# A change to a kernel

A Trainium2 kernel in Tile. Each change is traced through the code before it is run; then its result is given, and at the end why.

## The inputs

From the reference program:

~~~python
D_MODEL = 2048
BATCH = 1
SEQ = 512
DEPTH = 1
CHUNK = 64
D_MIX = D_MODEL
D_LRU = D_MIX // 2
D_POOL = D_MIX - D_LRU
LRU_HEADS = 16
LRU_HEAD_DIM = D_LRU // LRU_HEADS
CONV_WIDTH = 4
LRU_C = 8.0
POOL_WINDOWS = (2, 4, 8, 16)
POOL_GROUPS = len(POOL_WINDOWS)
POOL_GROUP_DIM = D_POOL // POOL_GROUPS
D_FF = ((8 * D_MODEL + 3 * 256 - 1) // (3 * 256)) * 256
N_MOD = 6
EPS = 1e-6
kernel_name = "hybrid_rglru_pool_swiglu_adaln"
_drawn_inputs = setup_inputs
def setup_inputs(seed: int = 0) -> dict:
    key = jax.random.key(seed)
    ks = jax.random.split(key, 24)
    f32 = jnp.float32
    nrm = lambda k, shape, s: jax.random.normal(k, shape, f32) * s
    a0 = jax.random.uniform(ks[12], (DEPTH, D_LRU), f32, 0.9, 0.999)
    s0 = a0 ** (1.0 / LRU_C)
    lam = jnp.log(s0) - jnp.log1p(-s0)
    return {
        "x": nrm(ks[0], (BATCH, SEQ, D_MODEL), 1.0),
        "c": nrm(ks[1], (BATCH, D_MODEL), 1.0),
        "w_ada": nrm(ks[2], (DEPTH, D_MODEL, N_MOD * D_MODEL), 0.5 * D_MODEL ** -0.5),
        "b_ada": nrm(ks[3], (DEPTH, N_MOD * D_MODEL), 0.02),
        "g_norm_mix": 1.0 + nrm(ks[4], (DEPTH, D_MODEL), 0.05),
        "w_in": nrm(ks[5], (DEPTH, D_MODEL, 2 * D_LRU + D_POOL), D_MODEL ** -0.5),
        "w_conv": nrm(ks[6], (DEPTH, CONV_WIDTH, D_LRU), CONV_WIDTH ** -0.5),
        "b_conv": nrm(ks[7], (DEPTH, D_LRU), 0.02),
        "w_rg_a": nrm(ks[8], (DEPTH, LRU_HEADS, LRU_HEAD_DIM, LRU_HEAD_DIM), LRU_HEAD_DIM ** -0.5),
        "b_rg_a": nrm(ks[9], (DEPTH, D_LRU), 0.02),
        "w_rg_i": nrm(ks[10], (DEPTH, LRU_HEADS, LRU_HEAD_DIM, LRU_HEAD_DIM), LRU_HEAD_DIM ** -0.5),
        "b_rg_i": nrm(ks[11], (DEPTH, D_LRU), 0.02),
        "lru_lambda": lam,
        "w_pool": nrm(ks[13], (DEPTH, POOL_GROUPS, POOL_GROUP_DIM, POOL_GROUP_DIM), POOL_GROUP_DIM ** -0.5),
        "ls_pool": 1.0 + nrm(ks[14], (DEPTH, POOL_GROUPS, POOL_GROUP_DIM), 0.1),
        "w_out": nrm(ks[15], (DEPTH, D_MIX, D_MODEL), D_MIX ** -0.5),
        "g_norm_ffn": 1.0 + nrm(ks[16], (DEPTH, D_MODEL), 0.05),
        "w_ffn_gate": nrm(ks[17], (DEPTH, D_MODEL, D_FF), D_MODEL ** -0.5),
        "w_ffn_up": nrm(ks[18], (DEPTH, D_MODEL, D_FF), D_MODEL ** -0.5),
        "w_ffn_down": nrm(ks[19], (DEPTH, D_FF, D_MODEL), D_FF ** -0.5),
        "g_norm_final": 1.0 + nrm(ks[20], (D_MODEL,), 0.05),
    }
def setup_inputs(seed=0):
    import zlib
    import numpy as np
    out = dict(_drawn_inputs(seed))
    spreads = {}
    factors = {'g_norm_mix': 3.609,
     'b_conv': 4.122,
     'b_rg_a': 25.373,
     'b_rg_i': 8.0,
     'ls_pool': 2.951,
     'g_norm_ffn': 3.991}
    for name, (base, spread) in spreads.items():
        noise = np.random.default_rng([zlib.crc32(name.encode()), seed]).standard_normal(out[name].shape)
        drawn = base * np.exp(spread * noise) if base else spread * noise
        out[name] = __import__('jax').numpy.asarray(drawn.astype(out[name].dtype))
    for name, factor in factors.items():
        out[name] = (out[name] * factor).astype(out[name].dtype)
    return out
~~~

## The kernel

This version passes the check below. Lines that stand in the diff are not repeated here, as marked.

~~~python
from collections import deque
from contextlib import ExitStack
import concourse.bass as bass
import concourse.tile as tile
from concourse import mybir
from concourse._compat import with_exitstack
from concourse.masks import make_identity
F32 = mybir.dt.float32
F32R = mybir.dt.float32r
I32 = mybir.dt.int32
AF = mybir.ActivationFunctionType
ALU = mybir.AluOpType
P = 128
D = 2048
T = 512
NT = T // P
KD = D // P
DL = D // 2
NL = DL // P
HD = 64
DFF = 5632
KF = DFF // P
CW = 4
EPS = 1e-6
WINDOWS = (2, 4, 8, 16)
PADW = 16
GELU_C0 = 0.7978845608028654
# ... lines 28 to 33 stand in the diff
RATE_B = 2.0
RATE_C = 2.6
RATE_D = 1.5
FFN_BLOCKS = (6, 6, 6, 6, 6, 6, 6, 2)
@with_exitstack
def hybrid_trunk(ctx: ExitStack, tc: tile.TileContext, a: dict, out: bass.AP):
    nc = tc.nc
    ctx.enter_context(nc.allow_non_contiguous_dma(reason="parameter rows"))
# ... lines 42 to 47 stand in the diff
    def padded():
        return pool.tile([P, PADW + T], F32, tag="blk", bufs=70, name=f"b{next(ids)}")
    def stage(tag, bufs, n0, n1, dt=F32):
# ... lines 51 to 59 stand in the diff
        return t
    def split_into(src, hi, lo):
        nc.scalar.activation(out=hi, in_=src, func=AF.Copy)
        nc.vector.tensor_tensor(out=lo, in0=src, in1=hi.bitcast(F32), op=ALU.subtract)
    def weights(src, n0, n1):
        raw = load(src, n0, n1)
        hi = stage("hi", 4, n0, n1, F32R)
        lo = stage("lo", 4, n0, n1, F32R)
        split_into(raw, hi, lo)
        return hi, lo
    def mm3(ps, l, r, start, stop):
        nc.tensor.matmul(ps, l[0], r[0], start=start, stop=False)
        nc.tensor.matmul(ps, l[0], r[1], start=False, stop=False)
        nc.tensor.matmul(ps, l[1], r[0], start=False, stop=stop)
    def split_new(src):
        hi, lo = blk(F32R), blk(F32R)
        split_into(src, hi, lo)
        return hi, lo
    ident = const.tile([P, P], F32, name="ident")
    make_identity(nc, ident)
    ones = const.tile([P, P], F32, name="ones")
    nc.vector.memset(ones, 1.0)
    ones_r = const.tile([P, P], F32R, name="ones_r")
# ... lines 83 to 94 stand in the diff
    nc.gpsimd.dma_start(out=rows_b[40:48, :], in_=a["b_rg_a"][0].rearrange("(r p) -> r p", p=P))
# ... lines 96 to 109 stand in the diff
        def col(tag):
            return const.tile([P, NT], F32, tag="rs_" + tag, bufs=4, name=f"rs{tag}{next(ids)}")[:, 0:n]
        v, s, r, q, r2 = (col(x) for x in "vsrqo")
        nc.vector.reduce_sum(out=v, in_=ss, axis=mybir.AxisListType.X)
        nc.vector.tensor_scalar(out=v, in0=v, scalar1=1.0 / D, scalar2=EPS, op0=ALU.mult, op1=ALU.add)
        nc.scalar.activation(out=s, in_=v, func=AF.Sqrt)
        nc.vector.reciprocal(out=r, in_=s)
        nc.vector.tensor_tensor(out=q, in0=r, in1=r, op=ALU.mult)
        nc.vector.tensor_tensor(out=q, in0=q, in1=v, op=ALU.mult)
        nc.vector.tensor_scalar(out=q, in0=q, scalar1=-0.5, scalar2=1.5, op0=ALU.mult, op1=ALU.add)
        nc.vector.tensor_tensor(out=r2, in0=q, in1=r, op=ALU.mult)
        return r2
    x2 = a["x"][0]
    xs = [[None] * 4 for _ in range(NT)]
    ss1 = const.tile([P, NT, 4], F32, name="ss1")
    for t in range(NT):
        for q in range(4):
            xt = blk()
            nc.sync.dma_start(out=xt, in_=x2[t * P:(t + 1) * P, q * 512:(q + 1) * 512])
            xs[t][q] = xt
            junk = blk()
            nc.scalar.activation(out=junk, in_=xt, func=AF.Square, accum_out=ss1[:, t, q:q + 1])
    rstd1 = rstd_from(ss1, NT)
    def scale_x(q):
        for t in range(NT):
            nc.vector.tensor_scalar(out=xs[t][q], in0=xs[t][q], scalar1=rstd1[:, t:t + 1], scalar2=None, op0=ALU.mult)
    w_ada = a["w_ada"][0].rearrange("(ko p) (s n) -> p ko s n", p=P, s=6)
    sh = [const.tile([P, KD], F32, name=f"sh{i}") for i in range(2)]
    gs = [const.tile([P, KD], F32, name=f"gs{i}") for i in range(2)]
    def ada_fma(acc, w, k):
        col = c_act[:, k:k + 1]
        acc = acc[k % 2]
        if k < 2:
            nc.vector.tensor_scalar(out=acc, in0=w, scalar1=col, scalar2=None, op0=ALU.mult)
        else:
            nc.vector.scalar_tensor_tensor(out=acc, in0=w, scalar=col, in1=acc, op0=ALU.mult, op1=ALU.add)
    def ada_columns(which, k0, nk, delay=0):
        ncols = nk * P
        acc = [blk()[:, 0:2 * ncols] for _ in range(2)]
        nko = 512 // ncols
        for ko in range(0, KD, nko):
            w = stage("raw", 6, nko, 2 * ncols)
            for i in range(2):
                nc.sync.dma_start(out=w[:, :, i * ncols:(i + 1) * ncols],
                                  in_=w_ada[:, ko:ko + nko, 3 * which + i, k0 * P:k0 * P + ncols])
            for i in range(nko):
                ada_fma(acc, w[:, i, :], ko + i)
# ... lines 157 to 163 stand in the diff
        b0 = which * 32
        g = gs[which][:, k0:k0 + nk]
        nc.vector.tensor_tensor(out=g, in0=ps[:, nk:2 * nk], in1=cols_a[:, b0 + 16 + k0:b0 + 16 + k0 + nk], op=ALU.add)
        gn = cols_a[:, 64 + 16 * which + k0:64 + 16 * which + k0 + nk]
        nc.vector.scalar_tensor_tensor(out=g, in0=g, scalar=1.0, in1=gn, op0=ALU.add, op1=ALU.mult)
        nc.vector.tensor_tensor(out=sh[which][:, k0:k0 + nk], in0=ps[:, 0:nk], in1=cols_a[:, b0 + k0:b0 + k0 + nk], op=ALU.add)
    def ada_rows(which, q, dst, delay=0):
        acc, bias = [blk(), blk()], blk()
        col = (which * 3 + 2) * D + q * 512
        nc.sync.dma_start(out=bias, in_=a["b_ada"][:, col:col + 512].broadcast_to([P, 512]))
        for ko in range(0, KD, 2):
            w = load(w_ada[:, ko:ko + 2, 3 * which + 2, q * 512:(q + 1) * 512], 2, 512)
            for i in range(2):
                ada_fma(acc, w[:, i, :], ko + i)
            yield
        nc.gpsimd.tensor_tensor(out=acc[0], in0=acc[0], in1=acc[1], op=ALU.add)
        yield
# ... lines 181 to 187 stand in the diff
        nc.vector.tensor_tensor(out=dst[q], in0=ps, in1=bias, op=ALU.add)
    side = deque()
    credit = [0.0]
    def tick(rate):
        credit[0] += rate
        while credit[0] >= 1.0:
            credit[0] -= 1.0
            while side:
                if next(side[0], side) is not side:
                    break
                side.popleft()
    def finish_side():
        while side:
# ... lines 201 to 210 stand in the diff
        nc.scalar.activation(out=full, in_=ps, func=AF.Identity, scale=gs[0][:, k:k + 1], bias=sh[0][:, k:k + 1])
        split_into(full, hi, lo)
        h[k] = (hi, lo)
# ... lines 214 to 234 stand in the diff
                    else:
                        pd = padded()
                        nc.gpsimd.memset(pd[:, 0:PADW], 0.0)
                        proj[n] = pd
                    nc.scalar.activation(out=proj[n][:, -T:], in_=ps, func=AF.Copy)
# ... lines 240 to 246 stand in the diff
    starts = [sum(ADA_CHUNKS[:i]) for i in range(len(ADA_CHUNKS))]
    first = ada_columns(0, 0, ADA_CHUNKS[0], 1)
    for _ in range(KD // 4 + 1):
        next(first)
    param_columns(rows_a, cols_a, 96)
    scale_x(0)
    for _ in first:
# ... lines 254 to 269 stand in the diff
    def lru_conv(j):
        xr = proj.pop(j)
        cv = blk()
        nc.scalar.activation(out=cv, in_=xr, func=AF.Identity, scale=cols_b[:, 24 + j:25 + j], bias=cols_b[:, 32 + j:33 + j])
        for s in (1, 2, 3):
            r = (3 - s) * 8 + j
            nc.vector.scalar_tensor_tensor(out=cv[:, s:], in0=xr[:, 0:T - s], scalar=cols_b[:, r:r + 1], in1=cv[:, s:],
                                           op0=ALU.mult, op1=ALU.add)
        return cv, split_new(cv)
    def lru_gates(j, cv, parts):
        gates = []
        for g in range(2):
            ps = mmps()
            wh, wl = bd[g][j // 4]
            mm3(ps, (wh[:, j % 4, :], wl[:, j % 4, :]), parts, True, True)
            gt = blk()
            nc.scalar.activation(out=gt, in_=ps, func=AF.Sigmoid, bias=cols_b[:, 40 + 8 * g + j:41 + 8 * g + j])
            gates.append(gt)
        nc.gpsimd.tensor_tensor(out=cv, in0=cv, in1=gates[1], op=ALU.mult)
        return gates[0], cv
    def lru_decay(j, r, cv):
        dec = blk()
        nc.scalar.activation(out=dec, in_=r, func=AF.Exp, scale=spn[:, j:j + 1])
        nc.scalar.activation(out=r, in_=r, func=AF.Tanh, scale=sp[:, j:j + 1])
        nc.vector.scalar_tensor_tensor(out=cv, in0=dec, scalar=1.0, in1=cv, op0=ALU.add, op1=ALU.mult)
        return dec, r, cv
    def lru_scan(j, dec, u, cv):
        nc.scalar.activation(out=u, in_=u, func=AF.Sqrt, bias=tiny)
        nc.vector.tensor_tensor(out=cv, in0=cv, in1=u, op=ALU.mult)
        nc.vector.tensor_tensor_scan(out=u, data0=dec, data1=cv, initial=0.0, op0=ALU.mult, op1=ALU.add)
        return u
    def gelu_in(j, ps):
        gr, t1 = blk(), blk()
        nc.scalar.activation(out=gr, in_=ps, func=AF.Copy, scale=0.5)
        nc.scalar.activation(out=t1, in_=ps, func=AF.Square)
        nc.gpsimd.tensor_scalar(out=t1, in0=t1, scalar1=2.0 * GELU_C1, scalar2=2.0 * GELU_C0, op0=ALU.mult, op1=ALU.add)
        nc.gpsimd.tensor_tensor(out=t1, in0=t1, in1=gr, op=ALU.mult)
        return gr, t1
    def lru_out(j, hr, gr, t1):
        nc.scalar.activation(out=t1, in_=t1, func=AF.Tanh)
        nc.gpsimd.tensor_tensor(out=gr, in0=gr, in1=hr, op=ALU.mult)
        nc.vector.scalar_tensor_tensor(out=gr, in0=t1, scalar=1.0, in1=gr, op0=ALU.add, op1=ALU.mult)
        yt[j] = split_new(gr)
    w_pool = a["w_pool"][0]
    inv = const.tile([P, PADW], F32, name="inv")
    for i in range(PADW):
        nc.gpsimd.memset(inv[:, i:i + 1], 1.0 / (i + 1))
    def pool_sums(g, j):
        w = WINDOWS[g]
        cur, sft = proj[16 + 2 * g + j], 1
        while sft < w:
            nxt = padded()
            lo = 2 * sft - 1
            nc.gpsimd.tensor_tensor(out=nxt[:, lo:], in0=cur[:, lo:], in1=cur[:, lo - sft:PADW + T - sft], op=ALU.add)
            cur, sft = nxt, 2 * sft
        return cur
    def pool_mean(g, j, cur):
        w = WINDOWS[g]
        xp = proj.pop(16 + 2 * g + j)
        o = blk()
        nc.vector.scalar_tensor_tensor(out=o, in0=cur[:, PADW:], scalar=1.0 / w, in1=xp[:, PADW:], op0=ALU.mult, op1=ALU.subtract)
        nc.vector.tensor_tensor(out=o[:, 0:w - 1], in0=cur[:, PADW:PADW + w - 1], in1=inv[:, 0:w - 1], op=ALU.mult)
        nc.vector.tensor_tensor(out=o[:, 0:w - 1], in0=o[:, 0:w - 1], in1=xp[:, PADW:PADW + w - 1], op=ALU.subtract)
        return split_new(o)
    def pool_map(g, pooled):
        wh, wl = weights(w_pool[g].rearrange("(ko p) n -> p ko n", p=P), 2, 256)
        for j in range(2):
            ps = mmps()
            for k in range(2):
                mm3(ps, (wh[:, k, j * P:(j + 1) * P], wl[:, k, j * P:(j + 1) * P]), pooled[k], k == 0, k == 1)
            col = cols_b[:, 64 + 2 * g + j:65 + 2 * g + j]
            hi, lo = blk(F32R), blk(F32R)
            nc.scalar.activation(out=hi, in_=ps, func=AF.Copy, scale=col)
            nc.vector.scalar_tensor_tensor(out=lo, in0=ps, scalar=col, in1=hi.bitcast(F32), op0=ALU.mult, op1=ALU.subtract)
            yt[NL + 2 * g + j] = (hi, lo)
    gt1 = [None] * 4
    for q in range(4):
        side.append(ada_rows(0, q, gt1, 2))
    for k0 in range(0, KD, 2):
        side.append(ada_columns(1, k0, 2, 2))
    def small(tag, dt=F32):
        return const.tile([P, NL], dt, tag="sm_" + tag, bufs=1, name=f"sm_{tag}{next(ids)}")
    sp = small("sp")
    lam = cols_b[:, 56:64]
    zc, kk, r, pl, e2 = small("z"), small("k"), small("r"), small("p"), small("e", I32)
    ts, stt, tt = nc.vector.tensor_scalar, nc.vector.scalar_tensor_tensor, nc.vector.tensor_tensor
    stt(out=zc, in0=lam, scalar=-1.0, in1=lam, op0=ALU.mult, op1=ALU.min)
    ts(out=zc, in0=zc, scalar1=-87.0, scalar2=None, op0=ALU.max)
    magic = 12582912.0
    ts(out=kk, in0=zc, scalar1=1.4426950408889634, scalar2=magic, op0=ALU.mult, op1=ALU.add)
    ts(out=kk, in0=kk, scalar1=-magic, scalar2=None, op0=ALU.add)
    stt(out=r, in0=kk, scalar=-0.693359375, in1=zc, op0=ALU.mult, op1=ALU.add)
    stt(out=r, in0=kk, scalar=2.12194440e-4, in1=r, op0=ALU.mult, op1=ALU.add)
    ts(out=pl, in0=r, scalar1=1.0 / 5040, scalar2=None, op0=ALU.mult)
    for cf in (1.0 / 720, 1.0 / 120, 1.0 / 24, 1.0 / 6, 0.5, 1.0):
        stt(out=pl, in0=pl, scalar=cf, in1=r, op0=ALU.add, op1=ALU.mult)
    ts(out=e2, in0=kk, scalar1=127.0, scalar2=8388608.0, op0=ALU.add, op1=ALU.mult)
    y = small("y")
    stt(out=y, in0=pl, scalar=1.0, in1=e2.bitcast(F32), op0=ALU.add, op1=ALU.mult)
    ts(out=r, in0=y, scalar1=2.0, scalar2=None, op0=ALU.add)
    nc.vector.reciprocal(out=r, in_=r)
    tt(out=y, in0=y, in1=r, op=ALU.mult)
    tt(out=r, in0=y, in1=y, op=ALU.mult)
    ts(out=pl, in0=r, scalar1=1.0 / 17, scalar2=None, op0=ALU.mult)
    for n in (15, 13, 11, 9, 7, 5, 3):
        stt(out=pl, in0=pl, scalar=1.0 / n, in1=r, op0=ALU.add, op1=ALU.mult)
    stt(out=pl, in0=pl, scalar=1.0, in1=y, op0=ALU.add, op1=ALU.mult)
    ts(out=zc, in0=lam, scalar1=-1.0, scalar2=0.0, op0=ALU.mult, op1=ALU.max)
    stt(out=sp, in0=pl, scalar=2.0, in1=zc, op0=ALU.mult, op1=ALU.add)
    spn = small("spn")
    ts(out=spn, in0=sp, scalar1=-8.0, scalar2=None, op0=ALU.mult)
    ts(out=sp, in0=sp, scalar1=4.0, scalar2=None, op0=ALU.mult)
    bd = []
    for name in ("w_rg_a", "w_rg_i"):
        raw = stage("raw", 6, NL, P)
        nc.gpsimd.memset(raw, 0.0)
        src = a[name][0].rearrange("(r two) i j -> two i r j", two=2)
        nc.sync.dma_start(out=raw[0:HD, :, 0:HD], in_=src[0])
        nc.sync.dma_start(out=raw[HD:P, :, HD:P], in_=src[1])
        halves = []
        for i in range(2):
            hi, lo = (blk(F32R).rearrange("p (a b) -> p a b", a=4) for _ in range(2))
            split_into(raw[:, 4 * i:4 * i + 4, :], hi, lo)
            halves.append((hi, lo))
        bd.append(halves)
    gstart = 0
    late = []
    for ci, (c0, nk) in enumerate(zip(starts, ADA_CHUNKS)):
        nx = starts[ci + 1] if ci + 1 < len(starts) else None
        if nx is not None:
            side.append(ada_columns(0, nx, ADA_CHUNKS[ci + 1]))
        jobs = []
        n0 = 0
        while n0 < HELD:
            m = min(8 // nk, HELD - n0)
            jobs.append(held_job(c0, nk, n0, m))
            n0 += m
        if c0 + nk in GROUP_ENDS:
            gk = c0 + nk - gstart
            gj = []
            for base, cnt in ((HELD, NL - HELD), (22, 2), (20, 2), (18, 2), (16, 2)):
                n0 = base
                while n0 < base + cnt:
                    m = min(max(1, 8 // gk), base + cnt - n0)
                    gj.append(group_job(gstart, gk, n0, m))
                    n0 += m
            if nx is None:
                late = gj
            else:
                jobs = merge(jobs, gj)
            gstart = c0 + nk
# ... lines 421 to 428 stand in the diff
                    for k in range(nx, nx + ADA_CHUNKS[ci + 1]):
# ... lines 430 to 436 stand in the diff
                for k in range(nx, nx + ADA_CHUNKS[ci + 1]):
                    if k % 4 == 0:
                        scale_x(k // 4)
                    make_h(k)
# ... lines 441 to 456 stand in the diff
        gate[j] = lru_gates(j, *conv.pop(j))
    def do_decay(j):
        dec[j] = lru_decay(j, *gate.pop(j))
    def do_scan(j):
        hr[j] = lru_scan(j, *dec.pop(j))
    def do_out(j):
        lru_out(j, hr.pop(j), *gl.pop(j))
    def do_sums(g):
        pm[g] = [pool_sums(g, j) for j in range(2)]
    def do_means(g):
# ... lines 467 to 546 stand in the diff
    gt2 = [None] * 4
# ... lines 548 to 598 stand in the diff
                    ps = mmps()
                    for k in range(2):
                        fk = f[k]
                        mm3(ps, (fk[0][:, t * P:(t + 1) * P], fk[1][:, t * P:(t + 1) * P]), (ws[q][0][:, k, :], ws[q][1][:, k, :]),
                            k == 0, k == 1)
                    tmp = blk()
                    nc.vector.tensor_tensor(out=tmp, in0=ps, in1=gt2[q], op=ALU.mult)
                    nc.vector.tensor_tensor(out=x1[t][q], in0=x1[t][q], in1=tmp, op=ALU.add)
                    nc.scalar.activation(out=tmp, in_=x1[t][q], func=AF.Square, accum_out=ss[:, 0, q:q + 1])
                r = rstd_from(ss, 1)
                for q in range(4):
                    o = x1[t][q]
                    nc.vector.scalar_tensor_tensor(out=o, in0=o, scalar=r, in1=gfin[q], op0=ALU.mult, op1=ALU.mult)
                    nc.sync.dma_start(out=out[t * P:(t + 1) * P, q * 512:(q + 1) * 512], in_=o)
        f0 += nb
_INS = ["x", "c", "w_ada", "b_ada", "g_norm_mix", "w_in", "w_conv", "b_conv", "w_rg_a", "b_rg_a", "w_rg_i", "b_rg_i",
        "lru_lambda", "w_pool", "ls_pool", "w_out", "g_norm_ffn", "w_ffn_gate", "w_ffn_up", "w_ffn_down", "g_norm_final"]
def kernel(**inputs):
    import numpy as _np
    import concourse.bacc as _bacc
    from concourse.bass_utils import run_bass_kernel_spmd as _run
    nc = _bacc.Bacc("TRN2", target_bir_lowering=False, num_devices=1)
    arrays, args = {}, {}
    for name in _INS:
        v = _np.ascontiguousarray(inputs[name])
        arrays[f"in_{name}"] = v
        args[name] = nc.dram_tensor(f"in_{name}", v.shape, mybir.dt.from_np(v.dtype), kind="ExternalInput").ap()
    o = nc.dram_tensor("out_0", (T, D), F32, kind="ExternalOutput").ap()
    with tile.TileContext(nc) as tc:
        hybrid_trunk(tc, args, o)
    r = _run(nc, [arrays], core_ids=[0])
    return r.results[0]["out_0"].reshape(1, T, D)
~~~

## The check

Each version is built for the chip and then run in the instruction-level simulator with its race detector on. The run must end, and the outputs must be finite and agree with the reference within bounds. A version can fail by a data race, a semaphore race, a deadlock, NaN or inf, wrong values, a read of memory that it has not written, or a refusal by the build. The simulator fills memory that was never written with NaN and refuses most reads of bytes that still belong to an earlier tile. Tile gives a tile its slot at its first write; tiles of one tag take their slots in the order in which the code first writes them, while other ready work may be reordered; a deadlock over slots is found when the kernel is built.

## Change 1, to the kernel above

~~~diff
--- before.py
+++ after.py
@@ -28,6 +28,7 @@
 GELU_C1 = GELU_C0 * 0.044715
 ADA_CHUNKS = (1, 1, 2, 2, 2, 2, 2, 2, 2)
 GROUP_ENDS = (1, 2, 4, 6, 10, 16)
+LOOKAHEAD = 2
 RATE_A = 0.5
 HELD = 6
 EARLY = 0.65
@@ -42,6 +43,7 @@
     const = ctx.enter_context(tc.tile_pool(name="const", bufs=1))
     pool = ctx.enter_context(tc.tile_pool(name="pool", bufs=1))
     psum = ctx.enter_context(tc.tile_pool(name="psum", bufs=1, space=bass.MemoryType.PSUM))
+    ctx.enter_context(tc.manual_schedule())
     ids = iter(range(1 << 20))
     def blk(dt=F32):
         return pool.tile([P, PADW + T], dt, tag="blk", bufs=70, name=f"b{next(ids)}")[:, 0:T]
@@ -51,9 +53,7 @@
         t = pool.tile([P, 1024], dt, tag=tag, bufs=bufs, name=f"{tag}{next(ids)}")
         return t[:, 0:n0 * n1].rearrange("p (a b) -> p a b", a=n0)
     def mmps():
-        return psum.tile([P, 512], F32, tag="mm", bufs=6, name=f"mm{next(ids)}")
-    def auxps():
-        return psum.tile([P, 512], F32, tag="aux", bufs=2, name=f"aux{next(ids)}")
+        return psum.tile([P, 512], F32, tag="mm", bufs=8, name=f"mm{next(ids)}")
     def load(src, n0, n1):
         t = stage("raw", 6, n0, n1)
         nc.sync.dma_start(out=t, in_=src)
@@ -83,12 +83,6 @@
     nc.vector.tensor_copy(out=ones_r, in_=ones)
     rows_c = const.tile([16, P], F32, name="rows_c")
     nc.scalar.dma_start(out=rows_c, in_=a["c"][0].rearrange("(r p) -> r p", p=P))
-    rows_a = const.tile([96, P], F32, name="rows_a")
-    b_ada = a["b_ada"][0].rearrange("(r p) -> r p", p=P)
-    nc.gpsimd.dma_start(out=rows_a[0:32, :], in_=b_ada[0:32, :])
-    nc.gpsimd.dma_start(out=rows_a[32:64, :], in_=b_ada[48:80, :])
-    nc.gpsimd.dma_start(out=rows_a[64:80, :], in_=a["g_norm_mix"][0].rearrange("(r p) -> r p", p=P))
-    nc.gpsimd.dma_start(out=rows_a[80:96, :], in_=a["g_norm_ffn"][0].rearrange("(r p) -> r p", p=P))
     rows_b = const.tile([72, P], F32, name="rows_b")
     nc.gpsimd.dma_start(out=rows_b[0:32, :], in_=a["w_conv"][0].rearrange("i (r p) -> (i r) p", p=P))
     nc.gpsimd.dma_start(out=rows_b[32:40, :], in_=a["b_conv"][0].rearrange("(r p) -> r p", p=P))
@@ -96,14 +90,20 @@
     nc.gpsimd.dma_start(out=rows_b[48:56, :], in_=a["b_rg_i"][0].rearrange("(r p) -> r p", p=P))
     nc.gpsimd.dma_start(out=rows_b[56:64, :], in_=a["lru_lambda"][0].rearrange("(r p) -> r p", p=P))
     nc.gpsimd.dma_start(out=rows_b[64:72, :], in_=a["ls_pool"][0].rearrange("g (r p) -> (g r) p", p=P))
+    rows_a = const.tile([96, P], F32, name="rows_a")
+    b_ada = a["b_ada"][0].rearrange("(r p) -> r p", p=P)
+    nc.gpsimd.dma_start(out=rows_a[0:32, :], in_=b_ada[0:32, :])
+    nc.gpsimd.dma_start(out=rows_a[32:64, :], in_=b_ada[48:80, :])
+    nc.gpsimd.dma_start(out=rows_a[64:80, :], in_=a["g_norm_mix"][0].rearrange("(r p) -> r p", p=P))
+    nc.gpsimd.dma_start(out=rows_a[80:96, :], in_=a["g_norm_ffn"][0].rearrange("(r p) -> r p", p=P))
     c_act = const.tile([P, KD], F32, name="c_act")
-    tp = auxps()
+    tp = mmps()
     nc.tensor.transpose(out=tp[:, 0:16], in_=rows_c, identity=ident[0:16, 0:16])
     nc.scalar.activation(out=c_act, in_=tp[:, 0:16], func=AF.Silu)
     cols_a = const.tile([P, 96], F32, name="cols_a")
     cols_b = const.tile([P, 72], F32, name="cols_b")
     def param_columns(rows, cols, n):
-        tp = auxps()
+        tp = mmps()
         nc.tensor.transpose(out=tp[:, 0:n], in_=rows, identity=ident[0:n, 0:n])
         nc.vector.tensor_copy(out=cols, in_=tp[:, 0:n])
     def rstd_from(ss, n):
@@ -157,7 +157,7 @@
             yield
         for _ in range(delay):
             yield
-        ps = auxps()
+        ps = mmps()
         for j in range(2 * nk):
             for i in range(2):
                 nc.tensor.matmul(ps[:, j:j + 1], acc[i][:, j * P:(j + 1) * P], ones[:, 0:1], start=i == 0, stop=i == 1)
@@ -181,7 +181,7 @@
         hi, lo = split_new(acc[0])
         for _ in range(delay):
             yield
-        ps = auxps()
+        ps = mmps()
         nc.tensor.matmul(ps, ones_r, hi, start=True, stop=False)
         nc.tensor.matmul(ps, ones_r, lo, start=False, stop=True)
         dst[q] = blk()
@@ -201,10 +201,38 @@
             for _ in side.popleft():
                 pass
         credit[0] = 0.0
+    pend = deque()
+    deferred = []
+    steps_at = {}
+    slot_no = [None]
+    def at(slot, fn, *args):
+        steps_at.setdefault(slot, []).append((fn, args))
+    def after(n, fn):
+        deferred.append([n, fn])
+    def run_next():
+        run, w = pend.popleft()
+        run(*w)
+        for d in list(deferred):
+            d[0] -= 1
+            if d[0] <= 0:
+                deferred.remove(d)
+                d[1]()
+    def push(src, n0, n1, run, rate=0.0):
+        if slot_no[0] is not None:
+            for fn, args in steps_at.pop(slot_no[0], []):
+                fn(*args)
+            slot_no[0] += 1
+        tick(rate)
+        pend.append((run, weights(src, n0, n1)))
+        if len(pend) > LOOKAHEAD:
+            run_next()
+    def drain():
+        while pend:
+            run_next()
     w_in = a["w_in"][0].rearrange("(ko p) n -> p ko n", p=P)
     h = [None] * KD
     def make_h(k):
-        ps = auxps()
+        ps = mmps()
         for t in range(NT):
             nc.tensor.transpose(out=ps[:, t * P:(t + 1) * P], in_=xs[t][k // 4][:, (k % 4) * P:(k % 4 + 1) * P], identity=ident)
         hi, lo, full = blk(F32R), blk(F32R), blk()
@@ -214,21 +242,23 @@
     proj = {}
     held = {n: mmps() for n in range(HELD)}
     def held_job(k0, nk, n0, m):
-        def go():
-            w = weights(w_in[:, k0:k0 + nk, n0 * P:(n0 + m) * P], nk, m * P)
+        def run(hi, lo):
             for k in range(nk):
                 for j in range(m):
-                    mm3(held[n0 + j], (w[0][:, k, j * P:(j + 1) * P], w[1][:, k, j * P:(j + 1) * P]), h[k0 + k],
+                    mm3(held[n0 + j], (hi[:, k, j * P:(j + 1) * P], lo[:, k, j * P:(j + 1) * P]), h[k0 + k],
                         k0 + k == 0, k0 + k == KD - 1)
-        return go
+            if k0 + nk == KD:
+                for n in range(n0, n0 + m):
+                    proj[n] = blk()
+                    nc.scalar.activation(out=proj[n], in_=held.pop(n), func=AF.Copy)
+        return w_in[:, k0:k0 + nk, n0 * P:(n0 + m) * P], nk, m * P, run
     def group_job(k0, nk, n0, m):
-        def go():
-            w = weights(w_in[:, k0:k0 + nk, n0 * P:(n0 + m) * P], nk, m * P)
+        def run(hi, lo):
             for j in range(m):
                 n = n0 + j
-                ps = auxps()
+                ps = mmps()
                 for k in range(nk):
-                    mm3(ps, (w[0][:, k, j * P:(j + 1) * P], w[1][:, k, j * P:(j + 1) * P]), h[k0 + k], k == 0, k == nk - 1)
+                    mm3(ps, (hi[:, k, j * P:(j + 1) * P], lo[:, k, j * P:(j + 1) * P]), h[k0 + k], k == 0, k == nk - 1)
                 if k0 == 0:
                     if n < NL:
                         proj[n] = blk()
@@ -240,7 +270,7 @@
                 else:
                     dst = proj[n][:, -T:]
                     nc.vector.tensor_tensor(out=dst, in0=ps, in1=dst, op=ALU.add)
-        return go
+        return w_in[:, k0:k0 + nk, n0 * P:(n0 + m) * P], nk, m * P, run
     def merge(x, y):
         z = sorted([((i + 0.5) / len(x), 0, i) for i in range(len(x))] + [((i + 0.5) / len(y), 1, i) for i in range(len(y))])
         return [(x, y)[w][i] for _, w, i in z]
@@ -254,16 +284,21 @@
         pass
     make_h(0)
     param_columns(rows_b, cols_b, 72)
-    def project(tiles):
-        n0 = tiles[0]
-        pss = [mmps() for _ in tiles]
+    def project(tiles, done):
+        n0, m = tiles[0], len(tiles)
+        pss = []
+        def run_at(k0):
+            def run(hi, lo):
+                if k0 == 0:
+                    pss.extend(mmps() for _ in tiles)
+                for j, ps in enumerate(pss):
+                    for k in range(4):
+                        mm3(ps, (hi[:, k, j * P:(j + 1) * P], lo[:, k, j * P:(j + 1) * P]), h[k0 + k], k0 + k == 0, k0 + k == KD - 1)
+                if k0 + 4 == KD:
+                    done(pss)
+            return run
         for k0 in range(0, KD, 4):
-            slot(RATE_B)
-            w = weights(w_in[:, k0:k0 + 4, n0 * P:(n0 + len(tiles)) * P], 4, len(tiles) * P)
-            for j, ps in enumerate(pss):
-                for k in range(4):
-                    mm3(ps, (w[0][:, k, j * P:(j + 1) * P], w[1][:, k, j * P:(j + 1) * P]), h[k0 + k], k0 + k == 0, k0 + k == KD - 1)
-        return pss
+            push(w_in[:, k0:k0 + 4, n0 * P:(n0 + m) * P], 4, m * P, run_at(k0), RATE_B)
     yt = [None] * KD
     tiny = const.tile([P, 1], F32, name="tiny")
     nc.vector.memset(tiny, 1e-36)
@@ -421,8 +456,6 @@
         steps = KD * (ADA_CHUNKS[ci + 1] if nx is not None else 0) / 4
         early = max(1, int(len(jobs) * EARLY))
         for ji, job in enumerate(jobs):
-            if ji < early:
-                tick(steps / early)
             if ji == early:
                 finish_side()
                 if nx is not None:
@@ -430,7 +463,7 @@
                         if k % 4 == 0:
                             scale_x(k // 4)
                         make_h(k)
-            job()
+            push(*job, rate=steps / early if ji < early else 0.0)
         if early >= len(jobs):
             finish_side()
             if nx is not None:
@@ -441,16 +474,7 @@
     for n in range(HELD):
         proj[n] = blk()
         nc.scalar.activation(out=proj[n], in_=held[n], func=AF.Copy)
-    steps_at = {}
     conv, gate, dec, hr, gl, pm = {}, {}, {}, {}, {}, {}
-    slot_no = [0]
-    def at(slot, fn, *args):
-        steps_at.setdefault(slot, []).append((fn, args))
-    def slot(rate):
-        for fn, args in steps_at.pop(slot_no[0], []):
-            fn(*args)
-        slot_no[0] += 1
-        tick(rate)
     def do_conv(j):
         conv[j] = lru_conv(j)
     def do_gates(j):
@@ -467,80 +491,98 @@
         pm[g] = [pool_mean(g, j, pm[g][j]) for j in range(2)]
     def do_map(g):
         pool_map(g, pm.pop(g))
+    def do_gelu(p):
+        def done(pss):
+            for i in range(2):
+                gl[2 * p + i] = gelu_in(2 * p + i, pss[i])
+        return done
+    for j in range(4):
+        at(2 + j, do_conv, j)
+        at(4 + j, do_gates, j)
+        at(8, do_decay, j)
+        at(9 + j // 2, do_scan, j)
+        at(10 + j, do_conv, j + 4)
+        at(12 + j, do_gates, j + 4)
+        at(17, do_decay, j + 4)
+        at(18 + j // 2, do_scan, j + 4)
     for j in range(8):
-        at(j, do_conv, j)
-    for j in range(4):
-        at(j + 2, do_gates, j)
-        at(6, do_decay, j)
-        at(8 + j // 2, do_scan, j)
-    for j in range(4, 8):
-        at(10 + (j - 4) // 2, do_gates, j)
-        at(12, do_decay, j)
-        at(14 + (j - 4) // 2, do_scan, j)
-    for j in range(8):
-        at((15, 18, 22, 27)[j // 2] + j % 2, do_out, j)
+        at((17, 22, 26, 30)[j // 2] + j % 2, do_out, j)
     for i, g in enumerate((3, 2, 1, 0)):
-        s0 = (5, 7, 9, 11)[i]
+        s0 = (7, 10, 13, 15)[i]
         at(s0, do_sums, g)
         at(s0 + 3, do_means, g)
         at(s0 + 5, do_map, g)
+    slot_no[0] = 0
     for job in late:
-        slot(RATE_A)
-        job()
+        push(*job, rate=RATE_A)
     for p in range(4):
-        for j, ps in zip((2 * p, 2 * p + 1), project([8 + 2 * p, 9 + 2 * p])):
-            gl[j] = gelu_in(j, ps)
+        project((8 + 2 * p, 9 + 2 * p), do_gelu(p))
     w_out = a["w_out"][0].rearrange("(ko p) n -> p ko n", p=P)
     korder = [14, 15, 12, 13, 10, 11, 8, 9, 0, 1, 2, 3, 4, 5, 6, 7]
     x1 = [[None] * 4 for _ in range(NT)]
     x1t = [None] * KD
     ss2 = const.tile([P, NT, 4], F32, name="ss2")
-    for q in range(4):
-        xr_ = []
-        for t in range(NT):
-            xt = blk()
-            nc.sync.dma_start(out=xt, in_=x2[t * P:(t + 1) * P, q * 512:(q + 1) * 512])
-            xr_.append(xt)
-        pss = [mmps() for _ in range(NT)]
-        for i in range(0, KD, 2):
-            kp = korder[i]
-            slot(RATE_C)
-            w = weights(w_out[:, kp:kp + 2, q * 512:(q + 1) * 512], 2, 512)
+    def out_step(q, i, pss, xr):
+        def run(hi, lo):
+            if i == 0:
+                pss.extend(mmps() for _ in range(NT))
             for t in range(NT):
                 for k in range(2):
-                    yk = yt[kp + k]
-                    mm3(pss[t], (yk[0][:, t * P:(t + 1) * P], yk[1][:, t * P:(t + 1) * P]), (w[0][:, k, :], w[1][:, k, :]),
+                    yk = yt[korder[i] + k]
+                    mm3(pss[t], (yk[0][:, t * P:(t + 1) * P], yk[1][:, t * P:(t + 1) * P]), (hi[:, k, :], lo[:, k, :]),
                         i + k == 0, i + k == KD - 1)
+            if i + 2 == KD:
+                out_finish(q, pss, xr)
+        return run
+    def out_finish(q, pss, xr):
         for t in range(NT):
-            tmp, o = blk(), xr_[t]
+            tmp, o = blk(), xr[t]
             nc.vector.tensor_tensor(out=tmp, in0=pss[t], in1=gt1[q], op=ALU.mult)
-            nc.vector.tensor_tensor(out=o, in0=tmp, in1=o, op=ALU.add)
+            eng = nc.vector if q == 3 else nc.gpsimd
+            eng.tensor_tensor(out=o, in0=tmp, in1=o, op=ALU.add)
             x1[t][q] = o
-            junk = blk()
-            nc.scalar.activation(out=junk, in_=o, func=AF.Square, accum_out=ss2[:, t, q:q + 1])
+            nc.scalar.activation(out=tmp, in_=o, func=AF.Square, accum_out=ss2[:, t, q:q + 1])
+        if q < 3:
+            after(2, lambda: x1_transpose(q))
+        else:
+            x1_transpose(q)
+            ffn_input()
+    def x1_transpose(q):
         for k in range(4 * q, 4 * q + 4):
-            ps = auxps()
+            ps = mmps()
             for t in range(NT):
                 nc.tensor.transpose(out=ps[:, t * P:(t + 1) * P], in_=x1[t][q][:, (k % 4) * P:(k % 4 + 1) * P], identity=ident)
             x1t[k] = blk()
             nc.scalar.activation(out=x1t[k], in_=ps, func=AF.Copy)
-    finish_side()
-    rb_ps = auxps()
-    rstd2 = rstd_from(ss2, NT)
-    for t in range(NT):
-        dg = const.tile([P, P], F32, tag="diag", bufs=2, name=f"dg{t}")
-        nc.vector.tensor_scalar(out=dg, in0=ident, scalar1=rstd2[:, t:t + 1], scalar2=None, op0=ALU.mult)
-        nc.tensor.matmul(rb_ps[:, t * P:(t + 1) * P], ones, dg, start=True, stop=True)
-    rbc = blk()
-    nc.scalar.activation(out=rbc, in_=rb_ps, func=AF.Copy)
-    h2 = []
-    for k in range(KD):
+    rbc = []
+    h2 = [None] * KD
+    def ffn_input():
+        rb_ps = mmps()
+        rstd2 = rstd_from(ss2, NT)
+        for t in range(NT):
+            dg = const.tile([P, P], F32, tag="diag", bufs=4, name=f"dg{t}")
+            nc.vector.tensor_scalar(out=dg, in0=ident, scalar1=rstd2[:, t:t + 1], scalar2=None, op0=ALU.mult)
+            nc.tensor.matmul(rb_ps[:, t * P:(t + 1) * P], ones, dg, start=True, stop=True)
+        rbc.append(blk())
+        nc.scalar.activation(out=rbc[0], in_=rb_ps, func=AF.Copy)
+    def make_h2(k):
         hi, lo = blk(F32R), blk(F32R)
         full = x1t[k]
-        nc.vector.scalar_tensor_tensor(out=full, in0=full, scalar=gs[1][:, k:k + 1], in1=rbc, op0=ALU.mult, op1=ALU.mult)
+        nc.vector.scalar_tensor_tensor(out=full, in0=full, scalar=gs[1][:, k:k + 1], in1=rbc[0], op0=ALU.mult, op1=ALU.mult)
         nc.scalar.activation(out=hi, in_=full, func=AF.Identity, bias=sh[1][:, k:k + 1])
         nc.vector.scalar_tensor_tensor(out=lo, in0=full, scalar=sh[1][:, k:k + 1], in1=hi.bitcast(F32), op0=ALU.add, op1=ALU.subtract)
-        h2.append((hi, lo))
+        h2[k] = (hi, lo)
+    for q in range(4):
+        xr = []
+        for t in range(NT):
+            xt = blk()
+            nc.sync.dma_start(out=xt, in_=x2[t * P:(t + 1) * P, q * 512:(q + 1) * 512])
+            xr.append(xt)
+        pss = []
+        for i in range(0, KD, 2):
+            kp = korder[i]
+            push(w_out[:, kp:kp + 2, q * 512:(q + 1) * 512], 2, 512, out_step(q, i, pss, xr), RATE_C)
+    finish_side()
     wg = a["w_ffn_gate"][0].rearrange("(ko p) n -> p ko n", p=P)
     wu = a["w_ffn_up"][0].rearrange("(ko p) n -> p ko n", p=P)
     wd = a["w_ffn_down"][0].rearrange("(ko p) n -> p ko n", p=P)
@@ -548,51 +590,70 @@
     for q in range(4):
         side.append(ada_rows(1, q, gt2, 2))
     gfin = [None] * 4
-    def gate_up(n0):
-        pss = [[mmps() for _ in range(2)] for _ in range(2)]
+    def gate_up(n0, f):
+        pss = [[], []]
+        def run_at(k0, s):
+            def run(hi, lo):
+                if k0 == 0:
+                    pss[s].extend(mmps() for _ in range(2))
+                for k in range(k0, k0 + 4):
+                    if h2[k] is None:
+                        make_h2(k)
+                for j in range(2):
+                    for k in range(4):
+                        mm3(pss[s][j], (hi[:, k, j * P:(j + 1) * P], lo[:, k, j * P:(j + 1) * P]), h2[k0 + k],
+                            k0 + k == 0, k0 + k == KD - 1)
+                if k0 + 4 == KD and s == 1:
+                    for j in range(2):
+                        sg = blk()
+                        nc.scalar.activation(out=sg, in_=pss[0][j], func=AF.Silu)
+                        nc.vector.tensor_tensor(out=sg, in0=sg, in1=pss[1][j], op=ALU.mult)
+                        f.append(split_new(sg))
+            return run
         for k0 in range(0, KD, 4):
             for s, wsrc in enumerate((wg, wu)):
-                tick(RATE_D)
-                w = weights(wsrc[:, k0:k0 + 4, n0 * P:(n0 + 2) * P], 4, 2 * P)
-                for j in range(2):
-                    for k in range(4):
-                        mm3(pss[s][j], (w[0][:, k, j * P:(j + 1) * P], w[1][:, k, j * P:(j + 1) * P]), h2[k0 + k],
-                            k0 + k == 0, k0 + k == KD - 1)
-        res = []
-        for j in range(2):
-            sg = blk()
-            nc.scalar.activation(out=sg, in_=pss[0][j], func=AF.Silu)
-            nc.vector.tensor_tensor(out=sg, in0=sg, in1=pss[1][j], op=ALU.mult)
-            res.append(split_new(sg))
-        return res
+                push(wsrc[:, k0:k0 + 4, n0 * P:(n0 + 2) * P], 4, 2 * P, run_at(k0, s), RATE_D)
     def evac(ps, t, q, gate):
         tmp = blk()
         nc.vector.tensor_tensor(out=tmp, in0=ps, in1=gate, op=ALU.mult)
         nc.gpsimd.tensor_tensor(out=x1[t][q], in0=x1[t][q], in1=tmp, op=ALU.add)
+    def down(f0, nb, f, q):
+        pss = []
+        def run_at(i):
+            def run(hi, lo):
+                if i == 0:
+                    pss.extend(mmps() for _ in range(NT))
+                for t in range(NT):
+                    for k in range(2):
+                        fk = f[i + k]
+                        mm3(pss[t], (fk[0][:, t * P:(t + 1) * P], fk[1][:, t * P:(t + 1) * P]), (hi[:, k, :], lo[:, k, :]),
+                            i + k == 0, i + k == nb - 1)
+                if i + 2 == nb:
+                    for t in range(NT):
+                        evac(pss[t], t, q, gt2[q])
+            return run
+        for i in range(0, nb, 2):
+            push(wd[:, f0 + i:f0 + i + 2, q * 512:(q + 1) * 512], 2, 512, run_at(i))
     f0 = 0
     for bi, nb in enumerate(FFN_BLOCKS):
         f = []
         for n in range(0, nb, 2):
-            f += gate_up(f0 + n)
+            gate_up(f0 + n, f)
         if bi == 0:
             finish_side()
         if bi < len(FFN_BLOCKS) - 1:
             for q in range(4):
-                pss = [mmps() for _ in range(NT)]
-                for i in range(0, nb, 2):
-                    w = weights(wd[:, f0 + i:f0 + i + 2, q * 512:(q + 1) * 512], 2, 512)
-                    for t in range(NT):
-                        for k in range(2):
-                            fk = f[i + k]
-                            mm3(pss[t], (fk[0][:, t * P:(t + 1) * P], fk[1][:, t * P:(t + 1) * P]), (w[0][:, k, :], w[1][:, k, :]),
-                                i + k == 0, i + k == nb - 1)
-                for t in range(NT):
-                    evac(pss[t], t, q, gt2[q])
+                down(f0, nb, f, q)
         else:
             for q in range(4):
                 gfin[q] = blk()
                 nc.sync.dma_start(out=gfin[q], in_=a["g_norm_final"][None, q * 512:(q + 1) * 512].broadcast_to([P, 512]))
-            ws = [weights(wd[:, f0:f0 + 2, q * 512:(q + 1) * 512], 2, 512) for q in range(4)]
+            ws = []
+            for q in range(4):
+                ws.append(weights(wd[:, f0:f0 + 2, q * 512:(q + 1) * 512], 2, 512))
+                if pend:
+                    run_next()
+            drain()
             for t in range(NT):
                 ss = const.tile([P, 1, 4], F32, tag="ss", bufs=4, name=f"ss3_{t}")
                 for q in range(4):
~~~

### Trace

1. Hunks in order.
- LOOKAHEAD = 2 is added.
- `tc.manual_schedule()` is entered.
- Tags "mm" (6) and "aux" (2) become "mm" with 8 banks.
- The rows_a loads move after rows_b, and every `auxps` becomes `mmps`.
- `pend`, `push`, `run_next`, `drain` and `after` are added, and `at` moves up.
- held_job and group_job return `run`, and held_job now evacuates and pops held.
- project and the out stage become callbacks, and the LRU and pool slot table is renumbered.
- x1 adds move partly to GpSimd; junk becomes tmp; diag goes from 2 to 4.
- h2 is built lazily, and gate_up and down go through `push`.
- Unchanged: "blk" with 70 slots, "hi" and "lo" with 4, "raw" with 6.

2. Names. rows_a is loaded before `param_columns(rows_a, cols_a, 96)`. `rbc[0]` is read by make_h2, called only from gate_up runs. Those sit in `pend` behind the last out_step, which calls `ffn_input()`. `finish_side()` in the first chunk completes gs[1] and sh[1], before gate_up.

3. Does the old evacuation loop meet a popped key? The last chunk is c0=14, nk=2, with held jobs (0, m=4) and (4, m=2). `if len(pend) > LOOKAHEAD` leaves exactly those two in `pend`, so `in_=held[n]` still finds its tile. It copies a partial sum over k=0..13 into proj[n]. Late push 0 then runs held job (0,4) and push 1 runs (4,2). Both replace proj[n] with fresh tiles holding the full sum, before `at(2 + j, do_conv, j)`. The page on PSUM permits a synchronised read of a partial sum inside a group, and Tile supplies the synchronisation. The six copies are waste, not wrong values.

4. Weights. `pend` holds two on entry to push. A pool_map step adds a third hi/lo pair and push adds the fourth; maps fall in slots 12, 15, 18 and 20, never two together. At the tail, ws plus pend is 3, 3, 3, 4. Four slots suffice.

5. PSUM. Held takes 6 of 8 banks; group, make_h and ada tiles are each evacuated in turn. After that, project holds 2 and out or down 4; gate_up holds 4, with one or two for the side work. Each matmul group that stays open beside another has its own bank, so `start` clears nothing of another open group.

6. Slot table. Job s runs at the end of push s+2.
- The late jobs number 10: gk=6, m=1, order 6, 7, 22, 23, 20, 21, 18, 19, 16, 17. They run at pushes 2 to 11.
- Sums at 7, 10, 13 and 15 read tiles made at 5, 7, 9 and 11.
- project p occupies slots 10+4p to 13+4p, and its gelu runs at push 15+4p: 15, 19, 23, 27. do_out comes at 17, 22, 26, 30.
- out_step i=0 runs at 28 on yt[14], yt[15], made at 12. The last pair, 6 and 7, is made by 30 and 31 and read at 35.
Every value exists before its reader.

7. Callbacks. `after(2, ...)` loses one in the same run_next, so the transposes of quarter q follow the next job. q is the parameter of out_finish, so no late binding. The GpSimd add takes SBUF tmp and o only; the PSUM product stays on VectorE. The Square overwrites tmp after that add, a dependency Tile tracks.

8. Does "blk" with 70 slots hold under the new timing? In the first chunk `finish_side()` empties the deque, so the four gt1 tiles live from then on. After the main loop: h 32, gt1 4, bd 8, proj 16, together 60.
- Slot 8: h 32, gt1 4, bd 4, LRU proj 4, pool proj 8, sums 2, four (cv, gate) pairs 8, then four `dec` tiles: 66. It fits.
- Slot 13: conv(7) leaves 66, sums(1) makes it 68, with one transient: 69. It fits.

9. Slot 17 comes after gelu at push 15 and means(1) at 16. Live tiles:
- h 32, since projects 1 to 3 still read it to push 27;
- gt1 4;
- yt of groups 3 and 2: 8;
- group 1's pooled halves 4;
- group 0's xp and sums 4;
- hr[0..3] 4;
- cv and r for j=4..7: 8;
- gl[0], gl[1] 4.
The total is 68. bd is already gone after gates(7).

10. The list at slot 17 is decay(4) to decay(7), registered by the first loop, then do_out(0). Each decay does `dec = blk()` and writes it; r and cv are updated in place and nothing is released. dec(4) is the 69th tile and dec(5) the 70th. dec(6) and dec(7) need a 71st and a 72nd.

11. What could free a slot? In code order the next releases belong to do_out(0): hr[0] after the GpSimd multiply, t1 after the VectorE combination. Both lines are written after the four decays. The Tanh of do_out(0) is on ScalarE, behind the blocked Exp; the scans and means(0) are on VectorE, behind decay(7)'s combination. If the written order is kept, dec(6) waits for a release that comes after it: a cycle over slots, met at build.

12. Is there an escape? The GpSimd multiplies of do_out(0) and do_out(1) need only gl and hr, ready earlier, and would free hr[0] and hr[1]. A builder that lets GpSimd run ahead of ScalarE in slot order would find the two tiles. Under free reordering the version would also live. The new `tc.manual_schedule()` points to the written order, though its definition is not printed and the Trainium skill does not say how it orders.

13. Remaining places. At slot 23 the count returns to 68. Before the xr loads, h[0..7] is already released, so those four fit. In the tail `run_next()` fills f before it is read.

14. Weighing. Values, banks, weights and names hold; the partial read in step 3 is harmless. The one place that does not add up is 72 blk tiles against 70 at slot 17. The forecast is a deadlock over slots found at build, tempered by the escape through GpSimd. If it passes, the riskiest access is the partial copy of held[n], closed by the reassignment of `proj[n] = blk()` in held_job's run.

Verdict before the run: it deadlocks (chance of passing: 42 in 100).

### Result

The version deadlocked.

~~~text
DeadlockException: Deadlock detected!
Tile raw797_3544 (needed by I-3545, InstDMACopy from kernel.py::59) is waiting for a slot of tag 'raw' of pool 'pool' (bufs=6); all of that tag's slots are held by raw753_3319, raw758_3362, raw773_3406, raw776_3442, raw783_3484, raw792_3512.
Tile b752_3316 (needed by I-3318, InstTensorTensor from kernel.py::63) is waiting for a slot of tag 'blk' of pool 'pool' (bufs=70); all of that tag's slots are held by b102_399, b117_445, b132_491, b147_537, b244_1014, b245_1015, b282_1141, b284_1148, b295_1199, b296_1200, b299_1210, b300_1211, b345_1419, b346_1420, b349_1430, b350_1431, b395_1653, b396_1654, b399_1664, b400_1665, b432_1817, b433_1818, b436_1828, b437_1829, b470_2027, b471_2028, b474_2038, b475_2039, b507_2227, b508_2228, b511_2238, b512_2239, b534_2367, b535_2368, b538_2378, b539_2379, b53_233, b54_234, b605_2692, b613_2731,  [cut]
If the tiles on a line above must be live at the same time, raise bufs= for their tag or give some of them another tag.
  line 688, in kernel: with tile.TileContext(nc) as tc:
~~~

## Trying a fix

Steps 9 to 12 found this at slot 17. The four `dec` tiles fit through the GpSimd releases. The wait falls on b752, the `lo` of `do_out(0)`, as the 71st of 70. raw753 onward queue behind its subtract I-3318. Moving the decays beside their scans keeps four from piling up.

~~~diff
--- before.py
+++ after.py
@@ -504,5 +504,5 @@
         at(10 + j, do_conv, j + 4)
         at(12 + j, do_gates, j + 4)
-        at(17, do_decay, j + 4)
+        at(18 + j // 2, do_decay, j + 4)
         at(18 + j // 2, do_scan, j + 4)
     for j in range(8):
~~~

Slot 17 now runs only `do_out(0)`, which peaks at 68 and leaves 67. In slots 18 and 19 each decay adds one tile and its scan frees two, so the peak stays at 68, and the gelu at push 19 ends at 66. Each decay is registered before its scan. No space is added. A later fault, such as the partial copy of `held[n]`, may have been hidden by the deadlock. Chance of passing: 80 in 100.

The patched version stopped with an error in the simulator.

~~~text
RuntimeError: Attempt to read from psum tensor mm38_177 but that data is in the middle of an accumulation group. 
~~~

### A second try, on top of the first

The deadlock over slots is gone, and it hid a second fault: the simulator refuses a read of mm38_177 in the middle of an accumulation group. That tile is likely `held[0]`, and the reader is the old loop that step 3 called harmless. After the last chunk, `pend` still holds the held jobs (0, m=4) and (4, m=2). So each of the six tiles has only k=0..13, its `stop` at `k0 + k == KD - 1` is not issued, and `in_=held[n]` reads an open group. The change added the delay by `pend` and an evacuation inside held_job, but kept the loop. A repair can let only the finished sums be read. The copy in held_job's `run` already does so, hence the loop goes. The other printed PSUM reads follow their group's `stop`.

~~~diff
--- before.py
+++ after.py
@@ -472,7 +472,4 @@
                         scale_x(k // 4)
                     make_h(k)
-    for n in range(HELD):
-        proj[n] = blk()
-        nc.scalar.activation(out=proj[n], in_=held[n], func=AF.Copy)
     conv, gate, dec, hr, gl, pm = {}, {}, {}, {}, {}, {}
     def do_conv(j):
~~~

Late push 0 runs job (0, 4) and push 1 runs (4, 2), each with k=14 and 15 and then its copy, so proj[0..5] exist before `do_conv(0)` at slot 2. The loop's six blk tiles had no other reader, and dropping them only lowers the count. Slots stay within 70 by the recount. What remains is a fault that the stopped simulation had not yet reached, such as a race in the tail. Chance of passing: 90 in 100.

The patched version passed the check.

The pass confirms both patches together. The first alone got through the build and then stopped at the refused read; the second was not tested alone, and the patched version was not run on a chip. The deadlock is cured: fewer tiles are live at once. For the check, dropping the loop cures the refused read too. No output depended on that loop, so for the values of the kernel the second patch changes nothing: it removes unused copies that the simulator refuses. What is given up is the block of four decays: in slots 18 and 19 decay and scan alternate. By recount, `do_out(0)` and `do_out(1)` ahead of the decays in slot 17 would likely serve too.

## Why change 1 failed

The rule for slots comes from the message and the stated Tile behaviour: a tile needs a free slot at its first write. Before the change the decays of j=4..7 stood at slot 12, before the first gelu and `do_out(0)`.

Slot 17 asks for six tiles on top of 68: four `dec = blk()` and the two halves from `split_new(gr)`, together 74. Three are released by then, hr[0], hr[1] and the t1 of output 0, which leaves 71 wanted against 70. The other releases need the waiting subtract itself or, such as those of the scans, VectorE work written behind it.

The second rule comes from the simulator's message: a PSUM tensor may not be read while its accumulation group is open. Before the change each held job issued its matmuls at once, so every group had its `stop` before the loop copied it. With two jobs left in `pend`, it did not. The Trainium skill's page on PSUM allows a synchronised read of a partial sum on hardware, and those copies had no reader.

On a chip. The build stops while the instructions are being ordered, so no program exists and nothing reaches a chip.

The trace in hindsight. The forecast of a deadlock was right. Step 9 decided it: 68 live tiles at slot 17 recounts correctly.

Step 11's cycle at dec(6), put under "If the written order is kept", did not occur: all four dec tiles and the hi half of yt[0] got slots, and its lo half was stuck.

Step 12 is false where "would also live" takes GpSimd running ahead for an escape: two hr tiles let the decays through, but not both halves of `do_out(0)`. Free reordering on VectorE itself was not run.

Step 14's "72 blk tiles against 70" omits those two halves.

Step 3's order of events holds, but its "waste, not wrong values" did not make the copies acceptable: the check refused the first such read once the deadlock was gone. Step 14 repeats that mistake in "the partial read in step 3 is harmless" and "closed by the reassignment": replacing proj[n] later does not undo a read of an open group. The patched version passed without those copies.

To carry over. When a change retimes steps that share one tile tag under `tc.manual_schedule()`, add up the live tiles at the busiest slot together with every tile that all steps of that slot request, the last one included, and check that each release needed does not sit behind the waiting instruction on its own engine, or depend on work that does. When it also delays matmuls through a queue, check that every reader of their PSUM tiles is delayed past the group's `stop`: an earlier read gets at most a partial sum, and this simulator refuses it even where nothing uses the copy.
